# A change to a kernel

A Trainium2 kernel in raw Bass. Each change is traced through the code before it is run; then its result is given, and at the end why.

## The inputs

From the reference program:

~~~python
D_MODEL = 2048
BATCH = 1
SEQ = 256
DEPTH = 1
HEAD_DIM = 128
MIX_WIDTH = D_MODEL
A_WIDTH = MIX_WIDTH // 2
B_WIDTH = MIX_WIDTH - A_WIDTH
A_HEADS = A_WIDTH // HEAD_DIM
B_SUB_DIM = HEAD_DIM // 2
B_HEADS = B_WIDTH // (2 * B_SUB_DIM)
B_VDIM = 2 * B_SUB_DIM
IN_WIDTH = 3 * A_WIDTH + 3 * B_WIDTH
D_FF = 5632
ROPE_THETA = 500000.0
ROPE_FRACTION = 4
DILATED_PATTERNS = ((128, 1), (512, 4), (2048, 16))
Q_BLOCK = 128
EPS = 1e-6
kernel_name = "hybrid_dilated_diff_macaron_block"
_drawn_inputs = setup_inputs
def setup_inputs(seed: int = 0) -> dict:
    key = jax.random.key(seed)
    ks = jax.random.split(key, 20)
    f32 = jnp.float32
    def nrm(k, shape, scale):
        return jax.random.normal(k, shape, f32) * scale
    def gain(k, shape):
        return 1.0 + 0.02 * jax.random.normal(k, shape, f32)
    return {
        "x": jax.random.normal(ks[0], (BATCH, SEQ, D_MODEL), f32),
        "ffn1_norm": gain(ks[1], (DEPTH, D_MODEL)),
        "ffn1_w_in": nrm(ks[2], (DEPTH, D_MODEL, 2 * D_FF), D_MODEL ** -0.5),
        "ffn1_w_out": nrm(ks[3], (DEPTH, D_FF, D_MODEL), D_FF ** -0.5),
        "mix_norm": gain(ks[4], (DEPTH, D_MODEL)),
        "w_in": nrm(ks[5], (DEPTH, D_MODEL, IN_WIDTH), D_MODEL ** -0.5),
        "a_q_norm": gain(ks[6], (DEPTH, HEAD_DIM)),
        "a_k_norm": gain(ks[7], (DEPTH, HEAD_DIM)),
        "b_q_norm": gain(ks[8], (DEPTH, B_SUB_DIM)),
        "b_k_norm": gain(ks[9], (DEPTH, B_SUB_DIM)),
        "lambda_q1": nrm(ks[10], (DEPTH, B_SUB_DIM), 0.1),
        "lambda_k1": nrm(ks[11], (DEPTH, B_SUB_DIM), 0.1),
        "lambda_q2": nrm(ks[12], (DEPTH, B_SUB_DIM), 0.1),
        "lambda_k2": nrm(ks[13], (DEPTH, B_SUB_DIM), 0.1),
        "a_out_norm": gain(ks[14], (DEPTH, HEAD_DIM)),
        "b_out_norm": gain(ks[15], (DEPTH, B_VDIM)),
        "w_out": nrm(ks[16], (DEPTH, MIX_WIDTH, D_MODEL), MIX_WIDTH ** -0.5),
        "ffn2_norm": gain(ks[17], (DEPTH, D_MODEL)),
        "ffn2_w_in": nrm(ks[18], (DEPTH, D_MODEL, 2 * D_FF), D_MODEL ** -0.5),
        "ffn2_w_out": nrm(ks[19], (DEPTH, D_FF, D_MODEL), D_FF ** -0.5),
    }
def setup_inputs(seed=0):
    import zlib
    import numpy as np
    out = dict(_drawn_inputs(seed))
    spreads = {}
    factors = {'ffn1_norm': 4.724,
     'a_q_norm': 5.378,
     'a_k_norm': 5.477,
     'b_q_norm': 6.316,
     'b_k_norm': 5.483,
     'lambda_q1': 200.0,
     'a_out_norm': 99.676,
     'b_out_norm': 123.568,
     'ffn2_norm': 26.12,
     'lambda_q2': 59.568,
     'lambda_k2': 26.12}
    for name, (base, spread) in spreads.items():
        noise = np.random.default_rng([zlib.crc32(name.encode()), seed]).standard_normal(out[name].shape)
        drawn = base * np.exp(spread * noise) if base else spread * noise
        out[name] = __import__('jax').numpy.asarray(drawn.astype(out[name].dtype))
    for name, factor in factors.items():
        out[name] = (out[name] * factor).astype(out[name].dtype)
    return out
~~~

## The kernel

This version passes the check below. Parts that the changes do not touch are left out, as marked.

~~~python
from contextlib import ExitStack
import numpy as np
import concourse.bass as bass
from concourse import mybir
ALU = mybir.AluOpType
ACT = mybir.ActivationFunctionType
F32 = mybir.dt.float32
F32R = mybir.dt.float32r
I32 = mybir.dt.int32
AX_X = mybir.AxisListType.X
P = 128
SEQ = 256
TT = SEQ // P
D = 2048
FF = 5632
HD = 128
SUB = 64
NC = 512
KT = 4
KD = D // P
KF = FF // P
EPS = 1e-6
ROPE_THETA = 500000.0
PATTERNS = ((128, 1), (512, 4), (2048, 16))
SCALE_A = HD ** -0.5
SCALE_B = SUB ** -0.5
LAMBDA_INIT = 0.8 - 0.6 * float(np.exp(-0.3 * 0))
MASKED = -1e30
ROOT_MAGIC = 0x5F3759DF
RAW = 4
RING = 4
UK = 2
PARTS_D = [KT] * (KD // KT)
PARTS_F = [KT] * 8 + [3] * 4
assert sum(PARTS_F) == KF and len(PARTS_F) % RAW == 0
UNITS_D, UNITS_F = 2 * len(PARTS_D), 2 * len(PARTS_F)
FFN_ITERS = FF // NC
HEADS_C = NC // HD
GROUP_AT = (2, 3, 0, 1)
GROUPS = len(GROUP_AT)
IN_UNITS = 20
IN_PIECES = ((0, 0), (0, 1), (0, 2), (0, 3), (1, 3), (1, 0), (1, 1), (1, 2))
IN_FREED = (2, 4, 6, 11, 13, 15, 17, 20)
IN_RAW = ((0, 0, 2), (0, 2, 2), (1, 0, 2), (1, 2, 2), (2, 0, 2), (2, 2, 2),
          (3, 0, 2), (3, 0, 2), (3, 2, 2), (3, 0, 2), (3, 2, 2), (4, 2, 2), (4, 0, 2),
          (5, 0, 2), (5, 2, 2), (6, 0, 2), (6, 2, 2), (7, 0, 2), (7, 2, 1), (7, 3, 1))
P1, P5, P2, P6, P4, P3, P7 = range(6, 13)
SUM_OF = {P5: 1, P7: 2, P6: 3, P4: 4}
assert len(IN_RAW) == IN_UNITS and IN_UNITS % RING == 0
B_GROUPS = 2
HEADS = GROUPS * HEADS_C
B_HEADS = B_GROUPS * HEADS_C
SEG = 3 * len(PARTS_D)
N_IN, N_OUT, N_QKV, N_PROJ = FFN_ITERS * 8, 4 * len(PARTS_F), GROUPS * SEG, 4 * len(PARTS_D)
PROJ_ORDER = [(c, j) for j in range(3) for c in (0, 1)] + [(2, 0), (2, 1), (2, 2), (0, 3), (1, 3), (2, 3)] + [(3, j) for j in range(4)]
PROJ_BANK = (0, 1, 2, 1)
PIECE = np.cumsum([0, N_IN, N_OUT, N_QKV, N_PROJ, N_IN, N_OUT]).tolist()
UNIT = np.cumsum([0, FFN_ITERS * IN_UNITS, 2 * N_OUT, 2 * N_QKV, 2 * N_PROJ, FFN_ITERS * IN_UNITS, 2 * N_OUT]).tolist()
READS = np.cumsum([[0, 0, 0], [FFN_ITERS, 0, 0], [2, 2, 0], [6, 6, 0], [1, 2, 1], [FFN_ITERS, 0, 0], [2, 2, 0]], axis=0).tolist()
IN1, OUT1, QKV, PROJ, IN2, OUT2 = range(6)
ROWS = np.cumsum([0, 4, FFN_ITERS, 4, 4, 4, FFN_ITERS]).tolist()
R_NORM1, R_FFN1, R_NORMX, R_MIX, R_NORM2, R_FFN2 = range(6)
TAIL = (0, 1, 1, 1, 1, 1, 2, 1, 1, 1, 1, 1, 1, 1, 2)
assert len(TAIL) == SEG + 3 and sum(TAIL) <= 2 * PROJ_ORDER.index((0, 3))
assert sum(TAIL[:SEG - 1]) <= 2 * PROJ_ORDER.index((2, 0))
XG_TURN = {21: 0, 24: 1, 27: 2}
XG_UPDATE = {23: 0, 25: 1, 27: 2, 35: 3}
XG_SQUARE = {24: 0, 26: 1, 29: 2}
# ... lines 69 to 79 left out
    return np.ascontiguousarray(np.concatenate(parts, axis=1))
N_CONST = P + TT * SEQ + 2 * TT * 16 + 2 * TT * 8
def hybrid_layer_kernel(nc, x, ffn1_norm, ffn1_w_in, ffn1_w_out, mix_norm, w_in, a_q_norm, a_k_norm, b_q_norm,
# ... lines 83 to 86 left out
    def tiled(w):
        return w[0].rearrange("(c p) n -> p c n", p=P)
    with ExitStack() as ctx:
        def sb(name, shape, dt=F32, stack=ctx):
            return stack.enter_context(nc.sbuf_tensor(name, shape, dt))
        def sem(name):
            return ctx.enter_context(nc.semaphore(name))
        x_sb = sb("x_sb", [P, TT, D])
        rows = sb("rows", [P, 2, TT, NC])
# ... lines 96 to 99 left out
        h_hi = sb("h_hi", [P, KD, SEQ], F32R)
        h_lo = sb("h_lo", [P, KD, SEQ], F32R)
# ... lines 102 to 107 left out
        sumsq = sb("sumsq", [P, TT, 4])
        rstd = sb("rstd", [P, TT])
        lam = sb("lam", [P, 4])
        root = sb("root", [P, 48])
        with ExitStack() as hidden:
            act_hi = sb("act_hi", [P, KF, SEQ], F32R, hidden)
            act_lo = sb("act_lo", [P, KF, SEQ], F32R, hidden)
# ... lines 115 to 137 left out
        acc = [ctx.enter_context(nc.psum_tensor(f"acc{i}", [P, TT, NC], F32)) for i in range(2)]
        turn = [ctx.enter_context(nc.psum_tensor(f"turn{i}", [P, TT * NC], F32)) for i in range(2)]
# ... lines 140 to 151 left out
        for half in (16, 8):
# ... lines 153 to 161 left out
        raw_landed = [sem(f"raw_landed{i}") for i in range(RAW)]
        hi_ready = sem("hi_ready")
        lo_ready = sem("lo_ready")
        units_used = sem("units_used")
        bank_free = [sem(f"bank_free{i}") for i in range(3)]
        rows_ready = sem("rows_ready")
        rows_turned = sem("rows_turned")
        turn_hi = sem("turn_hi")
        turn_split = sem("turn_split")
# ... lines 171 to 177 left out
        s_ready = sem("s_ready")
        sum_ready = sem("sum_ready")
        partial_copied = sem("partial_copied")
        partial_added = sem("partial_added")
        up_ready = sem("up_ready")
        gated = sem("gated")
# ... lines 184 to 205 left out
        def wait_read(eng, stage, q):
            b, before = place(stage, q)
            eng.wait_ge(bank_free[b], READS[stage][b] + before + 1)
# ... lines 209 to 214 left out
        def tail():
            return [(SEG * (GROUPS - 1) + i, sum(TAIL[:i]), count) for i, count in enumerate(TAIL)]
        xg_at = [1, 0, 1, 0]
        block = ctx.enter_context(nc.Block())
        @block.sync
        def _(sp):
            def load(src, col, k0, count, slot, freed=None):
                if freed is not None:
                    sp.wait_ge(lo_ready, freed)
                sp.dma_start(w_raw[:, slot % RAW, 0:count, :],
                             src[:, k0:k0 + count, bass.ds(col, NC)]).then_inc(raw_landed[slot % RAW], 16)
            def load_chunk(src, col, parts, stage, p0, first=0):
                for j in range(first, len(parts)):
                    load(src, col, sum(parts[:j]), parts[j], j, 2 * (p0 + j - RAW + 1) + UNIT[stage])
            def load_in(src, s_in, i, first=0):
                for n in range(first, len(IN_PIECES)):
                    half, piece = IN_PIECES[n]
                    if n >= RAW:
                        freed = i * IN_UNITS + (UNIT[s_in] + IN_FREED[n - RAW])
                    elif isinstance(i, int) and i == 0:
                        freed = UNIT[s_in] + 2 * (n - RAW + 1)
                    else:
                        freed = i * IN_UNITS + (UNIT[s_in] - IN_UNITS + IN_FREED[n + RAW])
                    load(src, i * NC + half * FF, piece * KT, KT, n, freed)
            def ffn(w1, w2, s_in, s_out, gain):
                gate_up = tiled(w1)
                if s_in == IN2:
                    load_in(gate_up, s_in, 0)
                with sp.Fori(1, FFN_ITERS) as i:
                    load_in(gate_up, s_in, i)
                down = tiled(w2)
                for j in range(RAW):
                    load(down, 0, sum(PARTS_F[:j]), PARTS_F[j], j, UNIT[s_out] - IN_UNITS + IN_FREED[j + RAW])
                if gain is not None:
                    sp.wait_ge(units_used, UNIT[s_out] - IN_UNITS + P7 + 1)
                    sp.dma_start(gain_row[:, :], gain.to_broadcast([P, D])).then_inc(gain_landed, 16)
                load_chunk(down, 0, PARTS_F, s_out, 0, RAW)
                with sp.Fori(1, 4) as n:
                    load_chunk(down, n * NC, PARTS_F, s_out, n * len(PARTS_F))
# ... lines 254 to 264 left out
                sp.dma_start(dst, gain.to_broadcast([P, gain.shape[1]])).then_inc(const_landed, 16)
            for n, vec in enumerate((lambda_q1, lambda_k1, lambda_q2, lambda_k2)):
                sp.dma_start(lam_in[:, n, :], vec.to_broadcast([P, SUB])).then_inc(const_landed, 16)
            load_in(gate_up1, IN1, 0, RAW)
            ffn(ffn1_w_in, ffn1_w_out, IN1, OUT1, mix_norm)
            qkv_w = tiled(w_in)
            for g in range(GROUPS):
# ... lines 272 to 286 left out
        def _(pe):
# ... lines 288 to 298 left out
            def chunk(parts, u0, vs, lhs, bank, split=None):
                for v in vs:
                    if split is not None and v % 2 == 0:
                        pe.wait_ge(turn_split, split + v // 2 + 1)
                    k0, count = unit_k(parts, v)
                    unit(u0 + v, v % RING, k0, count, lhs, bank, v == 0, v == 2 * len(parts) - 1)
            def bank_wait(stage, b, uses):
                if not isinstance(uses, int) or READS[stage][b] + uses:
                    pe.wait_ge(bank_free[b], uses + READS[stage][b])
            def turn_rows(r, buf, split, pair=None):
                pair = buf if pair is None else pair
                pe.wait_ge(rows_ready, r + 1)
                if split is not None:
                    pe.wait_ge(turn_split, split)
                for k in range(4):
                    for t in range(TT):
                        mm = nc.tensor.transpose(turn4[pair][:, k, t * P:(t + 1) * P],
                                                 rows[:, buf, t, k * P:(k + 1) * P], ident)
                mm.then_inc(rows_turned, 1)
            h, act = (h_hi, h_lo), (act_hi, act_lo)
            def in_unit(u0, v, k0, count, bank, start, stop):
                unit(u0 + v, v % RING, k0, count, h, bank, start, stop)
            def form(u0, v, lhs, o, start, stop):
                pe.wait_ge(lo_ready, u0 + v + 1)
                hi, lo = lhs
                for kk in range(UK):
                    nc.tensor.matmul(o, hi[:, kk, :], w_hi[:, v % RING, kk, :], start=start and kk == 0, stop=False)
                    nc.tensor.matmul(o, hi[:, kk, :], w_lo[:, v % RING, kk, :], start=False, stop=False)
                    mm = nc.tensor.matmul(o, lo[:, kk, :], w_hi[:, v % RING, kk, :], start=False,
                                          stop=stop and kk == UK - 1)
                mm.then_inc(units_used, 1)
            def block_of(k0, t):
                return tuple(a[:, k0:k0 + UK, t * P:(t + 1) * P] for a in h)
            def sum_of(n):
                return s_hi[:, n - 1], s_lo[:, n - 1]
            def hidden(s_in, i, r0, n, first):
                u0 = i * IN_UNITS + UNIT[s_in]
                bank_wait(s_in, 0, i)
                for v in range(4):
                    if first and v % 2 == 0:
                        pe.wait_ge(turn_split, r0 - 4 + v // 2 + 1)
                    in_unit(u0, v, 2 * v, UK, 0, v == 0, False)
                    if first and s_in == IN1 and v == 0:
                        turn_rows(r0 - 2, xg_at[2], r0 - 3)
                turn_rows(i + (r0 - 1), 0, i + (r0 - 1))
                if first:
                    pe.wait_ge(turn_split, r0 - 1)
                for v in range(4, 6):
                    in_unit(u0, v, 2 * v, UK, 0, False, False)
                if first:
                    pe.wait_ge(turn_split, r0)
                    if s_in == IN2:
                        pe.wait_ge(bank_free[2], READS[s_in][2])
                if n or not first:
                    pe.wait_ge(partial_copied, i * 3 + 3 * FFN_ITERS * n)
                form(u0, P1, block_of(KD - 4, 0), partial[0], True, True)
                if first:
                    pe.wait_ge(s_ready, n + 1)
                if n or not first:
                    pe.wait_ge(partial_added, i + FFN_ITERS * n)
                form(u0, P5, sum_of(1), partial[1], True, True)
                form(u0, P2, block_of(KD - 2, 0), banks[0][:, 0, :], False, True)
                pe.wait_ge(partial_copied, i * 3 + (3 * FFN_ITERS * n + 1))
                form(u0, P6, sum_of(2), partial[0], True, True)
                form(u0, P4, block_of(KD - 2, 1), banks[0][:, 1, :], False, True)
                if first:
                    bank_wait(s_in, 1, 0)
                else:
                    pe.wait_ge(rows_ready, i + r0)
                form(u0, P3, sum_of(4), banks[1][:, 0, :], True, False)
                pe.wait_ge(partial_copied, i * 3 + (3 * FFN_ITERS * n + 2))
                form(u0, P7, sum_of(3), partial[0], True, True)
                for v in range(P7 + 1, IN_UNITS):
                    k0 = 2 * (v - P7 - 1) if v < IN_UNITS - 1 else KD - 5
                    count = IN_RAW[v][2]
                    pe.wait_ge(lo_ready, u0 + v + 1)
                    for kk in range(count):
                        for t in range(TT):
                            hi, lo = (a[:, k0 + kk, t * P:(t + 1) * P] for a in h)
                            o = banks[1][:, t, :]
                            begun = t == 0 or v > P7 + 1 or kk > 0
                            nc.tensor.matmul(o, hi, w_hi[:, v % RING, kk, :], start=not begun, stop=False)
                            nc.tensor.matmul(o, hi, w_lo[:, v % RING, kk, :], start=False, stop=False)
                            mm = nc.tensor.matmul(o, lo, w_hi[:, v % RING, kk, :], start=False,
                                                  stop=v == IN_UNITS - 1 and kk == count - 1)
                    mm.then_inc(units_used, 1)
            def down(s_out, i, r0, turns):
                for b in range(2):
                    u0 = i * (2 * UNITS_F) + UNIT[s_out] + b * UNITS_F
                    bank_wait(s_out, b, i)
                    chunk(PARTS_F, u0, range(4), act, b)
                    if b < turns:
                        r = i * 2 + (r0 + FFN_ITERS - 1 + b)
                        turn_rows(r, b, r - b)
                    chunk(PARTS_F, u0, range(4, 20), act, b)
                    pe.wait_ge(turn_split, r0 + FFN_ITERS)
                    chunk(PARTS_F, u0, range(20, UNITS_F), act, b)
            def ffn(s_in, s_out, r0, n, final):
                hidden(s_in, 0, r0, n, True)
                with pe.Fori(1, FFN_ITERS) as i:
                    hidden(s_in, i, r0, n, False)
                if final:
                    down(s_out, 0, r0, 1)
                    down(s_out, 1, r0, 0)
                else:
                    with pe.Fori(0, 2) as i:
                        down(s_out, i, r0, 2)
# ... lines 406 to 508 left out
        def _(act):
            def split_hi(stage, first, last, parts):
                for v in range(first, last):
                    u = UNIT[stage] + v
                    count = unit_k(parts, v % (2 * len(parts)))[1]
                    act.wait_ge(raw_landed[v // 2 % RAW], (PIECE[stage] // RAW + v // 2 // RAW + 1) * 16)
                    if u >= RING:
                        act.wait_ge(units_used, u - RING + 1)
                    k0 = v % 2 * UK
                    nc.scalar.activation(w_hi[:, v % RING, 0:count, :], w_raw[:, v // 2 % RAW, k0:k0 + count, :],
                                         ACT.Copy).then_inc(hi_ready, 1)
            def split_in_hi(s_in, i, n, first, last):
                for v in range(first, last):
                    later, w = divmod(v, IN_UNITS)
                    piece, k0, count = IN_RAW[w]
                    if w in SUM_OF:
                        act.wait_ge(sum_ready, i * 4 + (4 * FFN_ITERS * n + SUM_OF[w]))
                    else:
                        act.wait_ge(raw_landed[piece % RAW],
                                    i * 32 + (PIECE[s_in] // RAW + 2 * later + piece // RAW + 1) * 16)
                    if not isinstance(i, int) or UNIT[s_in] + v >= RING:
                        act.wait_ge(units_used, i * IN_UNITS + (UNIT[s_in] + v - RING + 1))
                    nc.scalar.activation(w_hi[:, v % RING, 0:count, :], w_raw[:, piece % RAW, k0:k0 + count, :],
                                         ACT.Copy).then_inc(hi_ready, 1)
            def turn_split_hi(r, dst, k, pair):
                act.wait_ge(rows_turned, r + 1)
                nc.scalar.activation(dst[:, bass.ds(k, 4), :], turn4[pair], ACT.Copy).then_inc(turn_hi, 1)
            def square_x(n, c):
                for t in range(TT):
                    before = 2 * (4 * n + c) + t
                    if before:
                        act.wait_ge(x_squared, before)
                    nc.scalar.activation(dump[:, :], x_sb[:, t, c * NC:(c + 1) * NC],
                                         ACT.Square, accum_out=sumsq[:, t, c:c + 1]).then_inc(x_squared, 1)
            def copy_partial(s_in, i):
                act.wait_ge(units_used, i * IN_UNITS + (UNIT[s_in] + P1 + 1))
                nc.scalar.activation(rows[:, 0, 0, :], partial[0], ACT.Copy).then_inc(partial_copied, 1)
            def silu(s_in, i):
                act.wait_ge(bank_free[0], i + (READS[s_in][0] + 1))
                for t in range(TT):
                    s = nc.scalar.activation(rows[:, 0, t, :], rows[:, 0, t, :], ACT.Silu, scale=rstd[:, t:t + 1])
                s.then_inc(gated, 1)
            def hidden(s_in, i, n):
                split_in_hi(s_in, i, n, 8, 10)
                copy_partial(s_in, i)
                split_in_hi(s_in, i, n, 10, 18)
                silu(s_in, i)
                split_in_hi(s_in, i, n, 18, 24)
            def ffn(s_in, s_out, r0, n, updated, final):
                split_in_hi(s_in, 0, n, 4, 6)
                updated()
                square_x(2 * n, 3)
                split_in_hi(s_in, 0, n, 6, 7)
                act.wait_ge(rows_turned, r0)
                nc.scalar.activation(rows[:, 1, 0, :].rearrange("p (k s) -> p k s", s=SEQ), turn4[0][:, 0:UK, :],
                                     ACT.Copy).then_inc(half_copied, 1)
                turn_split_hi(r0 - 1, h_hi, 12, 0)
                act.wait_ge(s_raw_ready, n + 1)
                nc.scalar.activation(s_hi[:, :, :, :].rearrange("p f k s -> p (f k s)"),
                                     rows[:, 0, :, :].rearrange("p t n -> p (t n)"), ACT.Copy).then_inc(s_hi_ready, 1)
                split_in_hi(s_in, 0, n, 7, 8)
                act.wait_ge(s_ready, n + 1)
                act.wait_ge(rstd_ready, 2 * n + 1)
                hidden(s_in, 0, n)
                with act.Fori(1, FFN_ITERS) as i:
                    split_in_hi(s_in, i, n, 4, 8)
                    turn_split_hi(i + (r0 - 1), act_hi, i * 4 - 4, 0)
                    hidden(s_in, i, n)
                for c in range(4):
                    first = c * UNITS_F
                    split_hi(s_out, first + 4, first + 6, PARTS_F)
                    if c and not final:
                        wait_read(act, s_out, c - 1)
                        square_x(2 * n + 1, c - 1)
                    split_hi(s_out, first + 6, first + 8, PARTS_F)
                    r = r0 + FFN_ITERS - 1 + c
                    if c == 0:
                        turn_split_hi(r, act_hi, KF - 4, 0)
                    elif not final:
                        turn_split_hi(r, h_hi, 4 * (c - 1), xg_at[c - 1])
                    last = first + UNITS_F if final and c == 3 else first + UNITS_F + 4
                    split_hi(s_out, first + 8, last, PARTS_F)
# ... lines 591 to 666 left out
            act.dma_start(cst[:, 0:P], consts[:, 0:P]).then_inc(ident_landed, 16)
            for c in range(2):
                turn_split_hi(ROWS[R_NORM1] + c, h_hi, 4 * c, xg_at[c])
                split_in_hi(IN1, 0, 0, c, c + 1)
            for c in range(2):
                act.wait_ge(x_landed[c], 32)
                square_x(0, c)
            split_in_hi(IN1, 0, 0, 2, 3)
            turn_split_hi(ROWS[R_NORM1] + 2, h_hi, 8, xg_at[2])
            split_in_hi(IN1, 0, 0, 3, 4)
            act.wait_ge(x_landed[2], 32)
            square_x(0, 2)
            ffn(IN1, OUT1, ROWS[R_FFN1], 0, lambda: act.wait_ge(x_landed[3], 32), False)
# ... lines 680 to 712 left out
        def _(dve):
            chain = [0]
            def link(ins):
                chain[0] += 1
                ins.then_inc(dve_chain, 1)
                dve.wait_ge(dve_chain, chain[0])
            def split_lo(stage, first, last, parts):
                for v in range(first, last):
                    count = unit_k(parts, v % (2 * len(parts)))[1]
                    dve.wait_ge(hi_ready, UNIT[stage] + v + 1)
                    k0 = v % 2 * UK
                    nc.vector.tensor_tensor(w_lo[:, v % RING, 0:count, :], w_raw[:, v // 2 % RAW, k0:k0 + count, :],
                                            w_hi[:, v % RING, 0:count, :].bitcast(F32),
                                            ALU.subtract).then_inc(lo_ready, 1)
            def split_in_lo(s_in, i, first, last):
                for v in range(first, last):
                    piece, k0, count = IN_RAW[v % IN_UNITS]
                    dve.wait_ge(hi_ready, i * IN_UNITS + (UNIT[s_in] + v + 1))
                    nc.vector.tensor_tensor(w_lo[:, v % RING, 0:count, :], w_raw[:, piece % RAW, k0:k0 + count, :],
                                            w_hi[:, v % RING, 0:count, :].bitcast(F32),
                                            ALU.subtract).then_inc(lo_ready, 1)
            def weight_sum(o, a, b, op):
                nc.vector.tensor_tensor(o, a, b, op).then_inc(sum_ready, 1)
            def turn_split_lo(r, dst_hi, dst_lo, k, pair):
                dve.wait_ge(turn_hi, r + 1)
                nc.vector.tensor_tensor(dst_lo[:, bass.ds(k, 4), :], turn4[pair],
                                        dst_hi[:, bass.ds(k, 4), :].bitcast(F32),
                                        ALU.subtract).then_inc(turn_split, 1)
# ... lines 741 to 755 left out
            def norm_factor(n):
                dve.wait_ge(x_squared, 8 * (n + 1))
                link(nc.vector.tensor_reduce(rstd[:, :], sumsq[:, :, :], AX_X, ALU.add))
                inverse_root(rstd[:, :], rstd[:, :], D, rstd_ready, n + 1)
# ... lines 760 to 765 left out
                                        ALU.mult).then_inc(rows_ready, 1)
            def add(o, psum, other):
                return nc.vector.tensor_tensor(o, psum, other, ALU.add)
            def hidden(s_in, i, n, turned):
                g_0, g_1 = (w_raw[:, 3, k:k + UK, :] for k in (0, UK))
                u_0, u_1 = (w_raw[:, 0, k:k + UK, :] for k in (0, UK))
                sums = i * 4 + 4 * FFN_ITERS * n
                copies = i * 3 + 3 * FFN_ITERS * n
                split_in_lo(s_in, i, 4, 7)
                dve.wait_ge(raw_landed[0], i * 32 + (PIECE[s_in] // RAW + 2) * 16)
                weight_sum(g_0, u_0, g_0, ALU.subtract)
                weight_sum(u_0, u_1, u_0, ALU.subtract)
                turned()
                split_in_lo(s_in, i, 7, 8)
                weight_sum(g_0, u_1, g_0, ALU.subtract)
                split_in_lo(s_in, i, 8, 9)
                dve.wait_ge(sum_ready, sums + 3)
                weight_sum(g_1, g_1, g_0, ALU.subtract)
                split_in_lo(s_in, i, 9, 13)
                dve.wait_ge(units_used, i * IN_UNITS + (UNIT[s_in] + P6 + 1))
                dve.wait_ge(partial_copied, copies + 1)
                add(rows[:, 1, 0, :], partial[0], rows[:, 0, 0, :]).then_inc(partial_copied, 1)
                split_in_lo(s_in, i, 13, 16)
                dve.wait_ge(units_used, i * IN_UNITS + (UNIT[s_in] + P7 + 1))
                dve.wait_ge(partial_copied, copies + 2)
                add(rows[:, 0, 1, :], partial[0], rows[:, 1, 0, :]).then_inc(partial_copied, 1)
                add(rows[:, 1, 0, :], partial[1], rows[:, 1, 0, :])
                split_in_lo(s_in, i, 16, 17)
                dve.wait_ge(partial_copied, copies + 3)
                add(rows[:, 1, 1, :], partial[1], rows[:, 0, 1, :]).then_inc(partial_added, 1)
                dve.wait_ge(partial_added, i + (FFN_ITERS * n + 1))
                add(rows[:, 0, :, :], acc[0][:, :, :], rows[:, 0, :, :]).then_inc(bank_free[0], 1)
                split_in_lo(s_in, i, 17, 24)
                dve.wait_ge(units_used, i * IN_UNITS + (UNIT[s_in] + IN_UNITS))
                add(rows[:, 1, :, :], acc[1][:, :, :], rows[:, 1, :, :]).then_inc(up_ready, 1)
                dve.wait_ge(up_ready, i + (FFN_ITERS * n + 1))
                dve.wait_ge(gated, i + (FFN_ITERS * n + 1))
                for t in range(TT):
                    s = nc.vector.scalar_tensor_tensor(rows[:, 0, t, :], rows[:, 1, t, :], rstd[:, t:t + 1],
                                                       rows[:, 0, t, :], ALU.mult, ALU.mult)
                s.then_inc(rows_ready, 1)
            def activation_sums(n, r):
                x_1 = rows[:, 1, 0, :].rearrange("p (k s) -> p k s", s=SEQ)
                a_11, a_21 = x_1[:, :, 0:P], x_1[:, :, P:2 * P]
                a_12, a_22 = turn4[0][:, UK:2 * UK, 0:P], turn4[0][:, UK:2 * UK, P:2 * P]
                sums = rows[:, 0, :, :].rearrange("p t (g k s) -> p (t g) k s", g=2, k=UK)
                dve.wait_ge(half_copied, n + 1)
                dve.wait_ge(turn_hi, r)
                link(nc.vector.tensor_tensor(sums[:, 0], a_22, a_21, ALU.add))
                nc.vector.tensor_tensor(sums[:, 2], a_11, a_21, ALU.subtract)
                link(nc.vector.tensor_tensor(sums[:, 1], sums[:, 0], a_11, ALU.subtract))
                nc.vector.tensor_tensor(sums[:, 3], a_12, sums[:, 1], ALU.subtract).then_inc(s_raw_ready, 1)
            def split_sums(n):
                dve.wait_ge(s_hi_ready, n + 1)
                nc.vector.tensor_tensor(s_lo[:, :, :, :].rearrange("p f k s -> p (f k s)"),
                                        rows[:, 0, :, :].rearrange("p t n -> p (t n)"),
                                        s_hi[:, :, :, :].rearrange("p f k s -> p (f k s)").bitcast(F32),
                                        ALU.subtract).then_inc(s_ready, 1)
# ... lines 824 to 829 left out
                s.then_inc(bank_free[bank], 1)
                wait_read(dve, stage, c)
            def ffn(s_in, s_out, r0, n, final):
                def first_turned():
                    activation_sums(n, r0)
                    turn_split_lo(r0 - 1, h_hi, h_lo, 12, 0)
                    split_sums(n)
                    norm_factor(2 * n)
                    if n == 0:
                        lambda_sums()
                hidden(s_in, 0, n, first_turned)
                with dve.Fori(1, FFN_ITERS) as i:
                    hidden(s_in, i, n, lambda: turn_split_lo(i + (r0 - 1), act_hi, act_lo, i * 4 - 4, 0))
                for c in range(4):
                    first = c * UNITS_F
                    split_lo(s_out, first + 4, first + 8, PARTS_F)
                    r = r0 + FFN_ITERS - 1 + c
                    if c == 0:
                        turn_split_lo(r, act_hi, act_lo, KF - 4, 0)
                    elif not final:
                        turn_split_lo(r, h_hi, h_lo, 4 * (c - 1), xg_at[c - 1])
                    last = first + UNITS_F if final and c == 3 else first + UNITS_F + 4
                    split_lo(s_out, first + 8, last, PARTS_F)
                    update_x(s_out, c, UNITS_F * (c + 1), 0.5)
                    if not final:
                        if c == 0:
                            dve.wait_ge(gain_landed, 16)
                        gain_x(r + 1, c, r)
            def lambda_sums():
                dve.wait_ge(const_landed, 16 * 11)
                pairs = lam_in[:, :, :].rearrange("p (n two) d -> p n two d", two=2)
                link(nc.vector.tensor_tensor(lam_prod[:, :, :], pairs[:, :, 0, :], pairs[:, :, 1, :], ALU.mult))
                nc.vector.tensor_reduce(lam[:, 0:2], lam_prod[:, :, :], AX_X, ALU.add).then_inc(lam_sums, 1)
                link(nc.vector.tensor_scalar(g_bo, g_bo, 1.0 - LAMBDA_INIT, None, ALU.mult))
# ... lines 864 to 946 left out
                gain_x(ROWS[R_NORM1] + c, c, 0)
            for c in range(3):
                if c == 2:
                    split_in_lo(IN1, 0, 2, 3)
                turn_split_lo(ROWS[R_NORM1] + c, h_hi, h_lo, 4 * c, xg_at[c])
                if c:
                    dve.wait_ge(x_landed[c + 1], 32)
                    gain_x(ROWS[R_NORM1] + c + 1, c + 1, c)
                if c < 2:
                    split_in_lo(IN1, 0, c, c + 1)
            split_in_lo(IN1, 0, 3, 4)
            ffn(IN1, OUT1, ROWS[R_FFN1], 0, False)
            for g in range(GROUPS):
                for j in range(SEG):
# ... lines 961 to 1000 left out
            def link(ins):
                chain[0] += 1
                ins.then_inc(pool_chain, 1)
                pool.wait_ge(pool_chain, chain[0])
# ... lines 1005 to 1023 left out
_INS = ["x", "ffn1_norm", "ffn1_w_in", "ffn1_w_out", "mix_norm", "w_in", "a_q_norm", "a_k_norm", "b_q_norm",
        "b_k_norm", "lambda_q1", "lambda_k1", "lambda_q2", "lambda_k2", "a_out_norm", "b_out_norm", "w_out",
        "ffn2_norm", "ffn2_w_in", "ffn2_w_out"]
def kernel(**inputs):
# ... lines 1028 to 1032 left out
    args = [nc.dram_tensor(n, a.shape, mybir.dt.from_np(a.dtype), kind="ExternalInput").ap()
            for n, a in arrays.items()]
    out = nc.dram_tensor("out_y", (1, SEQ, D), F32, kind="ExternalOutput").ap()
# ... lines 1036 to 1039 left out
~~~

## The check

Each version is built for the chip and then run in the instruction-level simulator with its race detector on. The run must end, and the outputs must be finite and agree with the reference within bounds. A version can fail by a data race, a semaphore race, a deadlock, NaN or inf, wrong values, a read of memory that it has not written, or a refusal by the build. The simulator fills memory that was never written with NaN and refuses most reads of bytes that still belong to an earlier tile.

## Change 1, to the kernel above

~~~diff
--- before.py
+++ after.py
@@ -39,8 +39,10 @@
 GROUP_AT = (2, 3, 0, 1)
 GROUPS = len(GROUP_AT)
 IN_UNITS = 20
+IN_LOOPS = FFN_ITERS - 1
+IN_FIRST = 16
 IN_PIECES = ((0, 0), (0, 1), (0, 2), (0, 3), (1, 3), (1, 0), (1, 1), (1, 2))
-IN_FREED = (2, 4, 6, 11, 13, 15, 17, 20)
+IN_FREED = (2, 4, 6, 11, 14, 16, 18, 20)
 IN_RAW = ((0, 0, 2), (0, 2, 2), (1, 0, 2), (1, 2, 2), (2, 0, 2), (2, 2, 2),
           (3, 0, 2), (3, 0, 2), (3, 2, 2), (3, 0, 2), (3, 2, 2), (4, 2, 2), (4, 0, 2),
           (5, 0, 2), (5, 2, 2), (6, 0, 2), (6, 2, 2), (7, 0, 2), (7, 2, 1), (7, 3, 1))
@@ -55,7 +57,8 @@
 PROJ_ORDER = [(c, j) for j in range(3) for c in (0, 1)] + [(2, 0), (2, 1), (2, 2), (0, 3), (1, 3), (2, 3)] + [(3, j) for j in range(4)]
 PROJ_BANK = (0, 1, 2, 1)
 PIECE = np.cumsum([0, N_IN, N_OUT, N_QKV, N_PROJ, N_IN, N_OUT]).tolist()
-UNIT = np.cumsum([0, FFN_ITERS * IN_UNITS, 2 * N_OUT, 2 * N_QKV, 2 * N_PROJ, FFN_ITERS * IN_UNITS, 2 * N_OUT]).tolist()
+UNITS_IN = IN_FIRST + IN_LOOPS * IN_UNITS
+UNIT = np.cumsum([0, UNITS_IN, 2 * N_OUT, 2 * N_QKV, 2 * N_PROJ, UNITS_IN, 2 * N_OUT]).tolist()
 READS = np.cumsum([[0, 0, 0], [FFN_ITERS, 0, 0], [2, 2, 0], [6, 6, 0], [1, 2, 1], [FFN_ITERS, 0, 0], [2, 2, 0]], axis=0).tolist()
 IN1, OUT1, QKV, PROJ, IN2, OUT2 = range(6)
 ROWS = np.cumsum([0, 4, FFN_ITERS, 4, 4, 4, FFN_ITERS]).tolist()
@@ -108,7 +111,7 @@
         sumsq = sb("sumsq", [P, TT, 4])
         rstd = sb("rstd", [P, TT])
         lam = sb("lam", [P, 4])
-        root = sb("root", [P, 48])
+        root = sb("root", [P, 56])
         with ExitStack() as hidden:
             act_hi = sb("act_hi", [P, KF, SEQ], F32R, hidden)
             act_lo = sb("act_lo", [P, KF, SEQ], F32R, hidden)
@@ -226,21 +229,22 @@
             def load_chunk(src, col, parts, stage, p0, first=0):
                 for j in range(first, len(parts)):
                     load(src, col, sum(parts[:j]), parts[j], j, 2 * (p0 + j - RAW + 1) + UNIT[stage])
-            def load_in(src, s_in, i, first=0):
-                for n in range(first, len(IN_PIECES)):
-                    half, piece = IN_PIECES[n]
+            def load_first(src, s_in, first=0):
+                for n in range(first, 2 * len(PARTS_D)):
+                    load(src, n // len(PARTS_D) * FF, n % len(PARTS_D) * KT, KT, n, UNIT[s_in] + 2 * (n - RAW + 1))
+            def load_in(src, s_in, i):
+                base = UNIT[s_in] + IN_FIRST
+                for n, (half, piece) in enumerate(IN_PIECES):
                     if n >= RAW:
-                        freed = i * IN_UNITS + (UNIT[s_in] + IN_FREED[n - RAW])
-                    elif isinstance(i, int) and i == 0:
-                        freed = UNIT[s_in] + 2 * (n - RAW + 1)
+                        freed = i * IN_UNITS + (base + IN_FREED[n - RAW])
                     else:
-                        freed = i * IN_UNITS + (UNIT[s_in] - IN_UNITS + IN_FREED[n + RAW])
-                    load(src, i * NC + half * FF, piece * KT, KT, n, freed)
+                        freed = i * IN_UNITS + (base - IN_UNITS + IN_FREED[n + RAW])
+                    load(src, i * NC + (NC + half * FF), piece * KT, KT, n, freed)
             def ffn(w1, w2, s_in, s_out, gain):
                 gate_up = tiled(w1)
                 if s_in == IN2:
-                    load_in(gate_up, s_in, 0)
-                with sp.Fori(1, FFN_ITERS) as i:
+                    load_first(gate_up, s_in)
+                with sp.Fori(0, IN_LOOPS) as i:
                     load_in(gate_up, s_in, i)
                 down = tiled(w2)
                 for j in range(RAW):
@@ -265,7 +269,7 @@
                 sp.dma_start(dst, gain.to_broadcast([P, gain.shape[1]])).then_inc(const_landed, 16)
             for n, vec in enumerate((lambda_q1, lambda_k1, lambda_q2, lambda_k2)):
                 sp.dma_start(lam_in[:, n, :], vec.to_broadcast([P, SUB])).then_inc(const_landed, 16)
-            load_in(gate_up1, IN1, 0, RAW)
+            load_first(gate_up1, IN1, RAW)
             ffn(ffn1_w_in, ffn1_w_out, IN1, OUT1, mix_norm)
             qkv_w = tiled(w_in)
             for g in range(GROUPS):
@@ -331,42 +335,39 @@
                 return tuple(a[:, k0:k0 + UK, t * P:(t + 1) * P] for a in h)
             def sum_of(n):
                 return s_hi[:, n - 1], s_lo[:, n - 1]
-            def hidden(s_in, i, r0, n, first):
-                u0 = i * IN_UNITS + UNIT[s_in]
-                bank_wait(s_in, 0, i)
+            def hidden_first(s_in, r0):
+                u0 = UNIT[s_in]
+                bank_wait(s_in, 0, 0)
+                if s_in == IN1:
+                    chunk(PARTS_D, u0, range(1), h, 0, r0 - 4)
+                    turn_rows(r0 - 2, xg_at[2], r0 - 3)
+                    chunk(PARTS_D, u0, range(1, 4), h, 0, r0 - 4)
+                else:
+                    chunk(PARTS_D, u0, range(4), h, 0, r0 - 4)
+                turn_rows(r0 - 1, 0, r0 - 1)
+                chunk(PARTS_D, u0, range(4, 8), h, 0, r0 - 4)
+                bank_wait(s_in, 1, 0)
+                chunk(PARTS_D, u0 + 8, range(8), h, 1)
+            def hidden(s_in, i, r0, n):
+                u0 = i * IN_UNITS + (UNIT[s_in] + IN_FIRST)
+                copies = i * 3 + 3 * IN_LOOPS * n
+                bank_wait(s_in, 0, i + 1)
                 for v in range(4):
-                    if first and v % 2 == 0:
-                        pe.wait_ge(turn_split, r0 - 4 + v // 2 + 1)
                     in_unit(u0, v, 2 * v, UK, 0, v == 0, False)
-                    if first and s_in == IN1 and v == 0:
-                        turn_rows(r0 - 2, xg_at[2], r0 - 3)
-                turn_rows(i + (r0 - 1), 0, i + (r0 - 1))
-                if first:
-                    pe.wait_ge(turn_split, r0 - 1)
+                pe.wait_ge(s_ready, n + 1)
+                turn_rows(i + r0, 0, i + r0)
                 for v in range(4, 6):
                     in_unit(u0, v, 2 * v, UK, 0, False, False)
-                if first:
-                    pe.wait_ge(turn_split, r0)
-                    if s_in == IN2:
-                        pe.wait_ge(bank_free[2], READS[s_in][2])
-                if n or not first:
-                    pe.wait_ge(partial_copied, i * 3 + 3 * FFN_ITERS * n)
+                if s_in == IN2:
+                    pe.wait_ge(bank_free[2], READS[s_in][2])
                 form(u0, P1, block_of(KD - 4, 0), partial[0], True, True)
-                if first:
-                    pe.wait_ge(s_ready, n + 1)
-                if n or not first:
-                    pe.wait_ge(partial_added, i + FFN_ITERS * n)
                 form(u0, P5, sum_of(1), partial[1], True, True)
                 form(u0, P2, block_of(KD - 2, 0), banks[0][:, 0, :], False, True)
-                pe.wait_ge(partial_copied, i * 3 + (3 * FFN_ITERS * n + 1))
+                pe.wait_ge(partial_copied, copies + 1)
                 form(u0, P6, sum_of(2), partial[0], True, True)
                 form(u0, P4, block_of(KD - 2, 1), banks[0][:, 1, :], False, True)
-                if first:
-                    bank_wait(s_in, 1, 0)
-                else:
-                    pe.wait_ge(rows_ready, i + r0)
                 form(u0, P3, sum_of(4), banks[1][:, 0, :], True, False)
-                pe.wait_ge(partial_copied, i * 3 + (3 * FFN_ITERS * n + 2))
+                pe.wait_ge(partial_copied, copies + 2)
                 form(u0, P7, sum_of(3), partial[0], True, True)
                 for v in range(P7 + 1, IN_UNITS):
                     k0 = 2 * (v - P7 - 1) if v < IN_UNITS - 1 else KD - 5
@@ -394,9 +395,9 @@
                     pe.wait_ge(turn_split, r0 + FFN_ITERS)
                     chunk(PARTS_F, u0, range(20, UNITS_F), act, b)
             def ffn(s_in, s_out, r0, n, final):
-                hidden(s_in, 0, r0, n, True)
-                with pe.Fori(1, FFN_ITERS) as i:
-                    hidden(s_in, i, r0, n, False)
+                hidden_first(s_in, r0)
+                with pe.Fori(0, IN_LOOPS) as i:
+                    hidden(s_in, i, r0, n)
                 if final:
                     down(s_out, 0, r0, 1)
                     down(s_out, 1, r0, 0)
@@ -522,12 +523,11 @@
                     later, w = divmod(v, IN_UNITS)
                     piece, k0, count = IN_RAW[w]
                     if w in SUM_OF:
-                        act.wait_ge(sum_ready, i * 4 + (4 * FFN_ITERS * n + SUM_OF[w]))
+                        act.wait_ge(sum_ready, i * 4 + (4 * IN_LOOPS * n + SUM_OF[w]))
                     else:
                         act.wait_ge(raw_landed[piece % RAW],
-                                    i * 32 + (PIECE[s_in] // RAW + 2 * later + piece // RAW + 1) * 16)
-                    if not isinstance(i, int) or UNIT[s_in] + v >= RING:
-                        act.wait_ge(units_used, i * IN_UNITS + (UNIT[s_in] + v - RING + 1))
+                                    i * 32 + (PIECE[s_in] // RAW + 2 * later + piece // RAW + 3) * 16)
+                    act.wait_ge(units_used, i * IN_UNITS + (UNIT[s_in] + IN_FIRST + v - RING + 1))
                     nc.scalar.activation(w_hi[:, v % RING, 0:count, :], w_raw[:, piece % RAW, k0:k0 + count, :],
                                          ACT.Copy).then_inc(hi_ready, 1)
             def turn_split_hi(r, dst, k, pair):
@@ -541,10 +541,10 @@
                     nc.scalar.activation(dump[:, :], x_sb[:, t, c * NC:(c + 1) * NC],
                                          ACT.Square, accum_out=sumsq[:, t, c:c + 1]).then_inc(x_squared, 1)
             def copy_partial(s_in, i):
-                act.wait_ge(units_used, i * IN_UNITS + (UNIT[s_in] + P1 + 1))
+                act.wait_ge(units_used, i * IN_UNITS + (UNIT[s_in] + IN_FIRST + P1 + 1))
                 nc.scalar.activation(rows[:, 0, 0, :], partial[0], ACT.Copy).then_inc(partial_copied, 1)
             def silu(s_in, i):
-                act.wait_ge(bank_free[0], i + (READS[s_in][0] + 1))
+                act.wait_ge(bank_free[0], i + (READS[s_in][0] + 2))
                 for t in range(TT):
                     s = nc.scalar.activation(rows[:, 0, t, :], rows[:, 0, t, :], ACT.Silu, scale=rstd[:, t:t + 1])
                 s.then_inc(gated, 1)
@@ -555,24 +555,30 @@
                 silu(s_in, i)
                 split_in_hi(s_in, i, n, 18, 24)
             def ffn(s_in, s_out, r0, n, updated, final):
-                split_in_hi(s_in, 0, n, 4, 6)
+                split_hi(s_in, 4, 6, PARTS_D)
                 updated()
                 square_x(2 * n, 3)
-                split_in_hi(s_in, 0, n, 6, 7)
-                act.wait_ge(rows_turned, r0)
+                split_hi(s_in, 6, 8, PARTS_D)
+                turn_split_hi(r0 - 1, h_hi, 12, 0)
+                split_hi(s_in, 8, 9, PARTS_D)
+                act.wait_ge(turn_split, r0)
                 nc.scalar.activation(rows[:, 1, 0, :].rearrange("p (k s) -> p k s", s=SEQ), turn4[0][:, 0:UK, :],
                                      ACT.Copy).then_inc(half_copied, 1)
-                turn_split_hi(r0 - 1, h_hi, 12, 0)
+                split_hi(s_in, 9, 10, PARTS_D)
                 act.wait_ge(s_raw_ready, n + 1)
                 nc.scalar.activation(s_hi[:, :, :, :].rearrange("p f k s -> p (f k s)"),
                                      rows[:, 0, :, :].rearrange("p t n -> p (t n)"), ACT.Copy).then_inc(s_hi_ready, 1)
-                split_in_hi(s_in, 0, n, 7, 8)
+                split_hi(s_in, 10, 12, PARTS_D)
                 act.wait_ge(s_ready, n + 1)
                 act.wait_ge(rstd_ready, 2 * n + 1)
-                hidden(s_in, 0, n)
-                with act.Fori(1, FFN_ITERS) as i:
+                act.wait_ge(units_used, UNIT[s_in] + UNITS_D)
+                for t in range(TT):
+                    s = nc.scalar.activation(rows[:, 0, t, :], acc[0][:, t, :], ACT.Silu, scale=rstd[:, t:t + 1])
+                s.then_inc(bank_free[0], 1)
+                split_hi(s_in, 12, 20, PARTS_D)
+                with act.Fori(0, IN_LOOPS) as i:
                     split_in_hi(s_in, i, n, 4, 8)
-                    turn_split_hi(i + (r0 - 1), act_hi, i * 4 - 4, 0)
+                    turn_split_hi(i + r0, act_hi, i * 4, 0)
                     hidden(s_in, i, n)
                 for c in range(4):
                     first = c * UNITS_F
@@ -667,13 +673,13 @@
             act.dma_start(cst[:, 0:P], consts[:, 0:P]).then_inc(ident_landed, 16)
             for c in range(2):
                 turn_split_hi(ROWS[R_NORM1] + c, h_hi, 4 * c, xg_at[c])
-                split_in_hi(IN1, 0, 0, c, c + 1)
+                split_hi(IN1, c, c + 1, PARTS_D)
             for c in range(2):
                 act.wait_ge(x_landed[c], 32)
                 square_x(0, c)
-            split_in_hi(IN1, 0, 0, 2, 3)
+            split_hi(IN1, 2, 3, PARTS_D)
             turn_split_hi(ROWS[R_NORM1] + 2, h_hi, 8, xg_at[2])
-            split_in_hi(IN1, 0, 0, 3, 4)
+            split_hi(IN1, 3, 4, PARTS_D)
             act.wait_ge(x_landed[2], 32)
             square_x(0, 2)
             ffn(IN1, OUT1, ROWS[R_FFN1], 0, lambda: act.wait_ge(x_landed[3], 32), False)
@@ -727,7 +733,7 @@
             def split_in_lo(s_in, i, first, last):
                 for v in range(first, last):
                     piece, k0, count = IN_RAW[v % IN_UNITS]
-                    dve.wait_ge(hi_ready, i * IN_UNITS + (UNIT[s_in] + v + 1))
+                    dve.wait_ge(hi_ready, i * IN_UNITS + (UNIT[s_in] + IN_FIRST + v + 1))
                     nc.vector.tensor_tensor(w_lo[:, v % RING, 0:count, :], w_raw[:, piece % RAW, k0:k0 + count, :],
                                             w_hi[:, v % RING, 0:count, :].bitcast(F32),
                                             ALU.subtract).then_inc(lo_ready, 1)
@@ -766,51 +772,52 @@
                                         ALU.mult).then_inc(rows_ready, 1)
             def add(o, psum, other):
                 return nc.vector.tensor_tensor(o, psum, other, ALU.add)
-            def hidden(s_in, i, n, turned):
+            def hidden(s_in, i, n, r):
+                u0 = UNIT[s_in] + IN_FIRST
                 g_0, g_1 = (w_raw[:, 3, k:k + UK, :] for k in (0, UK))
                 u_0, u_1 = (w_raw[:, 0, k:k + UK, :] for k in (0, UK))
-                sums = i * 4 + 4 * FFN_ITERS * n
-                copies = i * 3 + 3 * FFN_ITERS * n
+                sums = i * 4 + 4 * IN_LOOPS * n
+                copies = i * 3 + 3 * IN_LOOPS * n
+                done = i + (IN_LOOPS * n + 1)
                 split_in_lo(s_in, i, 4, 7)
-                dve.wait_ge(raw_landed[0], i * 32 + (PIECE[s_in] // RAW + 2) * 16)
+                dve.wait_ge(raw_landed[0], i * 32 + (PIECE[s_in] // RAW + 4) * 16)
                 weight_sum(g_0, u_0, g_0, ALU.subtract)
                 weight_sum(u_0, u_1, u_0, ALU.subtract)
-                turned()
+                turn_split_lo(r, act_hi, act_lo, i * 4, 0)
                 split_in_lo(s_in, i, 7, 8)
                 weight_sum(g_0, u_1, g_0, ALU.subtract)
                 split_in_lo(s_in, i, 8, 9)
                 dve.wait_ge(sum_ready, sums + 3)
                 weight_sum(g_1, g_1, g_0, ALU.subtract)
                 split_in_lo(s_in, i, 9, 13)
-                dve.wait_ge(units_used, i * IN_UNITS + (UNIT[s_in] + P6 + 1))
+                dve.wait_ge(units_used, i * IN_UNITS + (u0 + P6 + 1))
                 dve.wait_ge(partial_copied, copies + 1)
                 add(rows[:, 1, 0, :], partial[0], rows[:, 0, 0, :]).then_inc(partial_copied, 1)
                 split_in_lo(s_in, i, 13, 16)
-                dve.wait_ge(units_used, i * IN_UNITS + (UNIT[s_in] + P7 + 1))
+                dve.wait_ge(units_used, i * IN_UNITS + (u0 + P7 + 1))
                 dve.wait_ge(partial_copied, copies + 2)
                 add(rows[:, 0, 1, :], partial[0], rows[:, 1, 0, :]).then_inc(partial_copied, 1)
                 add(rows[:, 1, 0, :], partial[1], rows[:, 1, 0, :])
                 split_in_lo(s_in, i, 16, 17)
                 dve.wait_ge(partial_copied, copies + 3)
                 add(rows[:, 1, 1, :], partial[1], rows[:, 0, 1, :]).then_inc(partial_added, 1)
-                dve.wait_ge(partial_added, i + (FFN_ITERS * n + 1))
+                dve.wait_ge(partial_added, done)
                 add(rows[:, 0, :, :], acc[0][:, :, :], rows[:, 0, :, :]).then_inc(bank_free[0], 1)
                 split_in_lo(s_in, i, 17, 24)
-                dve.wait_ge(units_used, i * IN_UNITS + (UNIT[s_in] + IN_UNITS))
+                dve.wait_ge(units_used, i * IN_UNITS + (u0 + IN_UNITS))
                 add(rows[:, 1, :, :], acc[1][:, :, :], rows[:, 1, :, :]).then_inc(up_ready, 1)
-                dve.wait_ge(up_ready, i + (FFN_ITERS * n + 1))
-                dve.wait_ge(gated, i + (FFN_ITERS * n + 1))
+                dve.wait_ge(up_ready, done)
+                dve.wait_ge(gated, done)
                 for t in range(TT):
                     s = nc.vector.scalar_tensor_tensor(rows[:, 0, t, :], rows[:, 1, t, :], rstd[:, t:t + 1],
                                                        rows[:, 0, t, :], ALU.mult, ALU.mult)
                 s.then_inc(rows_ready, 1)
-            def activation_sums(n, r):
+            def activation_sums(n):
                 x_1 = rows[:, 1, 0, :].rearrange("p (k s) -> p k s", s=SEQ)
                 a_11, a_21 = x_1[:, :, 0:P], x_1[:, :, P:2 * P]
                 a_12, a_22 = turn4[0][:, UK:2 * UK, 0:P], turn4[0][:, UK:2 * UK, P:2 * P]
                 sums = rows[:, 0, :, :].rearrange("p t (g k s) -> p (t g) k s", g=2, k=UK)
                 dve.wait_ge(half_copied, n + 1)
-                dve.wait_ge(turn_hi, r)
                 link(nc.vector.tensor_tensor(sums[:, 0], a_22, a_21, ALU.add))
                 nc.vector.tensor_tensor(sums[:, 2], a_11, a_21, ALU.subtract)
                 link(nc.vector.tensor_tensor(sums[:, 1], sums[:, 0], a_11, ALU.subtract))
@@ -830,16 +837,24 @@
                 s.then_inc(bank_free[bank], 1)
                 wait_read(dve, stage, c)
             def ffn(s_in, s_out, r0, n, final):
-                def first_turned():
-                    activation_sums(n, r0)
-                    turn_split_lo(r0 - 1, h_hi, h_lo, 12, 0)
-                    split_sums(n)
-                    norm_factor(2 * n)
-                    if n == 0:
-                        lambda_sums()
-                hidden(s_in, 0, n, first_turned)
-                with dve.Fori(1, FFN_ITERS) as i:
-                    hidden(s_in, i, n, lambda: turn_split_lo(i + (r0 - 1), act_hi, act_lo, i * 4 - 4, 0))
+                split_lo(s_in, 4, 8, PARTS_D)
+                turn_split_lo(r0 - 1, h_hi, h_lo, 12, 0)
+                norm_factor(2 * n)
+                split_lo(s_in, 8, 9, PARTS_D)
+                activation_sums(n)
+                split_lo(s_in, 9, 10, PARTS_D)
+                split_sums(n)
+                split_lo(s_in, 10, 20, PARTS_D)
+                if n == 0:
+                    lambda_sums()
+                dve.wait_ge(bank_free[0], READS[s_in][0] + 1)
+                dve.wait_ge(units_used, UNIT[s_in] + 2 * UNITS_D)
+                for t in range(TT):
+                    s = nc.vector.scalar_tensor_tensor(rows[:, 0, t, :], acc[1][:, t, :], rstd[:, t:t + 1],
+                                                       rows[:, 0, t, :], ALU.mult, ALU.mult)
+                s.then_inc(rows_ready, 1)
+                with dve.Fori(0, IN_LOOPS) as i:
+                    hidden(s_in, i, n, i + r0)
                 for c in range(4):
                     first = c * UNITS_F
                     split_lo(s_out, first + 4, first + 8, PARTS_F)
@@ -947,14 +962,14 @@
                 gain_x(ROWS[R_NORM1] + c, c, 0)
             for c in range(3):
                 if c == 2:
-                    split_in_lo(IN1, 0, 2, 3)
+                    split_lo(IN1, 2, 3, PARTS_D)
                 turn_split_lo(ROWS[R_NORM1] + c, h_hi, h_lo, 4 * c, xg_at[c])
                 if c:
                     dve.wait_ge(x_landed[c + 1], 32)
                     gain_x(ROWS[R_NORM1] + c + 1, c + 1, c)
                 if c < 2:
-                    split_in_lo(IN1, 0, c, c + 1)
-            split_in_lo(IN1, 0, 3, 4)
+                    split_lo(IN1, c, c + 1, PARTS_D)
+            split_lo(IN1, 3, 4, PARTS_D)
             ffn(IN1, OUT1, ROWS[R_FFN1], 0, False)
             for g in range(GROUPS):
                 for j in range(SEG):
~~~

### Trace

1. The diff, in order.
   - Constants: `IN_LOOPS` = 10, `IN_FIRST` = 16, a changed `IN_FREED`, and `UNITS_IN` = 16 + 200 = 216 in place of 220.
   - `root` grows by 8 columns (32 bytes per partition).
   - SP: `load_first` handles the first column block, and `load_in` handles ten looped blocks into `w_raw`.
   - TensorE: `hidden_first` is a plain matmul into `acc[0]` then `acc[1]`. `hidden` serves only loop trips, with several waits removed.
   - ScalarE: `split_hi` for units 0..19, new positions for `half_copied` and `s_hi`, a Silu straight from `acc[0]`, and shifted counts.
   - VectorE: `split_lo` for units 0..19, moved sums, norm and lambda work, a direct gate from `acc[1]`, and shifted counts.
   - Start-up: units 0..3 use the plain splits.

2. Unit numbering. The first block has 8 gate and 8 up units, and each loop trip has 20. `split_hi(s_in, 12, 20, PARTS_D)` goes four past the block, so is the format right for loop units 0..3? Unit 16 uses `w_raw` slot 16//2%4 = 0 and ring 0; units 17, 18 and 19 use slots 0, 1, 1 with k0 = 2, 0, 2. `IN_RAW` starts (0,0,2), (0,2,2), (1,0,2), (1,2,2). These agree. 216 is a multiple of 4, so the ring positions hold in the stages that follow.

3. Landing counts. `N_IN` stays 88 pieces, 22 per slot. Unit 16 waits for (PIECE//4 + 8//4 + 1)*16, the third landing. `split_in_hi` at i = 0 for piece 2 waits for +3, and for piece 4 for +4; VectorE's `(PIECE[s_in] // RAW + 4) * 16` agrees. At i = 9 with `later` = 1 the count is 18 + 2 + 3 = 23, the first landing of the down weights.

4. Does any load overwrite a slot too early? `load_first` n = 4 waits for lo 2 and n = 7 for lo 8. In `load_in` at i = 0 the base is UNIT+16, so n = 0..3 wait for UNIT+10, 12, 14, 16. Those are exactly the last units on pieces 4..7 of the first block. In a looped trip the last users of pieces 4, 5, 6 are units 12, 14, 16, needing 13, 15, 17; the new 14, 16, 18 only wait longer. Unit 20 needs piece 0, freed at lo 14, and unit 22 needs piece 1, freed at lo 16, so no cycle arises. The columns are `i * NC + (NC + half * FF)`: block 1 at i = 0 and block 10 at i = 9.

5. TensorE's first block. Take r0 = 4 for IN1. `chunk` with split 0 waits for `turn_split` 1, 2, 3, 4 at v = 0, 2, 4, 6, covering each four columns of `h`. Row turns 2 and 3 remain after units 0 and 3. The bank-1 chunk starts with v = 0 and stops at v = 7, so the accumulation opens and closes. The body of `unit` is left out, but its call form is unchanged.

6. Could the three engines deadlock in the first block?
   - ScalarE splits 4..7, turns row 3 after TensorE transposes it, then splits unit 8, which needs `units_used` 5. Unit 4 needs `turn_split` 3 (issued by VectorE during start-up) and lo 5.
   - ScalarE next waits for `turn_split` r0. VectorE supplies that right after lo 7, needing only `turn_hi` r0, already posted.
   - VectorE's `norm_factor` needs 8 squares, all issued by ScalarE before split 6.
   - VectorE splits unit 8 and waits for `half_copied`; ScalarE posts it without needing the sums.
   - ScalarE splits unit 9 and waits for `s_raw_ready`, which VectorE posts before its lo 9. `s_hi_ready` and `s_ready` follow in turn.
   - Units 10 and 11 need `units_used` 7 and 8, for which `h` is complete.
   - Unit 19 needs `units_used` 16, reachable through lo 16.
   
   No cycle appears.

7. PSUM in `turn[0]`. `activation_sums` lost `dve.wait_ge(turn_hi, r)`. Can it collide with ScalarE? `turn_split_lo` now runs earlier and waits for `turn_hi` itself. ScalarE's half copy waits for `turn_split` r0, and VectorE then waits for `half_copied`. Accesses to that buffer alternate. TensorE's next transpose into it is guarded by `pe.wait_ge(s_ready, n + 1)` and by `rows_ready` r0+1, both after the sums. `turn_split` alone would not have covered that read.

8. `rows`. The half copy overwrites `rows[:, 1, 0]`, whose transpose precedes `turn_split` r0. Sums go into `rows[:, 0]` after row 3 was transposed. ScalarE's Silu overwrites `rows[:, 0]` after `s_ready`, hence after both splits have read it. VectorE's gate waits for `bank_free[0]` READS+1 and `units_used` UNIT+16 before reading both. The loop's `copy_partial` waits for unit P1, behind the transposes of `rows[:, 0]`; the Trainium skill says matmuls complete in program order.

9. PSUM accumulators. ScalarE reads `acc[0]` after `units_used` UNIT+8 while TensorE fills `acc[1]`, distinct 4 KiB pairs of banks. Loop trip 0 waits with `bank_wait(s_in, 0, i + 1)` before rewriting `acc[0]`. VectorE's read of `acc[1]` has no `bank_free[1]` increment; is the first `P3` write ordered? `turn_rows(i + r0, 0, i + r0)` waits for `rows_ready` r0+i+1, posted by that gate's last instruction, before any form unit. It closes.

10. Removed waits for `partial_copied` and `partial_added` before P1 and P5. In trip i > 0, `rows_ready` r0+i+1 comes after VectorE waited for its own `partial_copied` copies+3 and `partial_added`. So both partial buffers are read before TensorE rewrites them. In the second FFN, trip 0 is later still. The middle waits become `copies + 1` and `copies + 2` with 3*10*n, matching thirty posts per FFN.

11. Semaphore races. `bank_free[0]` now has a ScalarE post followed by ten VectorE posts. VectorE waits for READS+1 before its first, and ScalarE's post follows `units_used`, behind TensorE's `bank_wait`. The total is 11, as in `READS`. `silu` waits i+READS+2, reached by VectorE's own trip-i post. `gated`, `up_ready` and `sum_ready` count loop trips only, all with `IN_LOOPS`. `partial_copied` posts of successive trips are separated by the `rows_ready` chain.

12. Row numbers: the first gate posts r0+1 and trips post up to r0+11. Trip i turns r0+i into columns 4i..4i+3; the last is 36..39, and the unchanged output stage puts r0+10 at `KF - 4` = 40. Nothing of `act_hi` is missed.

13. `rstd` in VectorE's first gate: ScalarE's post on `bank_free[0]` follows its `rstd_ready` wait, so the value has landed. Operands of the new Silu and gate are fp32 with one PSUM tensor, legal by the Trainium skill's PSUM rules.

14. Split of IN2's first four units, the views of `root` and the body of `inverse_root` are left out; the piece format at the IN2 boundary is unchanged. Growth of 32 bytes is small.

15. Weighing. No fault was found. The riskiest access is the first loop trip's rewriting of `turn[0]` and `acc[1]`; it is closed by `s_ready` together with `rows_ready` r0+1. The arithmetic forms a plain first block with the same weights, so values should agree. The forecast is a pass, with the remaining doubt in the unseen lines.

Verdict before the run: it passes the check (chance of passing: 85 in 100).

### Result

The version passed the check. It also gave the right result on a Trainium2 chip.

## Why change 1 passed

A near version deadlocked:

~~~text
DeadlockException: Deadlock detected!
simulate(): machine quiescent with 43 timeline(s) still parked — deadlock:
  core 0 I-5818: parked on SemWait { wait: SyncWait { sync_type: semaphore, id: 107, ant_name: Some("raw_landed0"), wait_mode: sem_ge_imm, wait_value: Some(48), wait_reg: None }, receive_overhead_ns: 4 }
  core 0 I-763: parked on SemWait { wait: SyncWait { sync_type: semaphore, id: 112, ant_name: Some("lo_ready"), wait_mode: sem_ge_imm, wait_value: Some(1), wait_reg: None }, receive_overhead_ns: 29 }
[cut]
~~~

From that version to this one:

~~~diff
--- before.py
+++ after.py
@@ -674,11 +674,11 @@
             for c in range(2):
                 turn_split_hi(ROWS[R_NORM1] + c, h_hi, 4 * c, xg_at[c])
-                split_in_hi(IN1, 0, 0, c, c + 1)
+                split_hi(IN1, c, c + 1, PARTS_D)
             for c in range(2):
                 act.wait_ge(x_landed[c], 32)
                 square_x(0, c)
-            split_in_hi(IN1, 0, 0, 2, 3)
+            split_hi(IN1, 2, 3, PARTS_D)
             turn_split_hi(ROWS[R_NORM1] + 2, h_hi, 8, xg_at[2])
-            split_in_hi(IN1, 0, 0, 3, 4)
+            split_hi(IN1, 3, 4, PARTS_D)
             act.wait_ge(x_landed[2], 32)
             square_x(0, 2)
@@ -963,5 +963,5 @@
             for c in range(3):
                 if c == 2:
-                    split_in_lo(IN1, 0, 2, 3)
+                    split_lo(IN1, 2, 3, PARTS_D)
                 turn_split_lo(ROWS[R_NORM1] + c, h_hi, h_lo, 4 * c, xg_at[c])
                 if c:
@@ -969,6 +969,6 @@
                     gain_x(ROWS[R_NORM1] + c + 1, c + 1, c)
                 if c < 2:
-                    split_in_lo(IN1, 0, c, c + 1)
-            split_in_lo(IN1, 0, 3, 4)
+                    split_lo(IN1, c, c + 1, PARTS_D)
+            split_lo(IN1, 3, 4, PARTS_D)
             ffn(IN1, OUT1, ROWS[R_FFN1], 0, False)
             for g in range(GROUPS):
~~~

The easiest place to break was start-up. The change rebased `split_in_hi` to count loop trips only: its landing wait went from `+ 1` to `+ 3`, and its `units_used` wait lost the guard. For unit 0 at `i` = 0 it would ask for `(0 + 0 + 0 + 3) * 16` = 48 on `raw_landed[0]`, the third landing on slot 0.

That landing comes from `load_in`, whose first load waits for `lo_ready` 10. SP does not even get that far: `load_first` issues piece 4 only after `lo_ready` 2. VectorE raises `lo_ready` only after `hi_ready`, which ScalarE never posts. The cycle is closed.

The near version kept those calls at start-up, and its message shows exactly `raw_landed0` parked at 48. The instruction parked on `lo_ready` 1 is likely TensorE's first unit; the body of `unit` is left out. The near `split_in_lo` would also have asked for `hi_ready` 17.

The passing lines `split_hi(IN1, c, c + 1, PARTS_D)` and its siblings ask for 16, the first landing, and skip `units_used` below `RING`; `split_lo` asks for `hi_ready` 1 at unit 0. In the earlier kernel `+ 1` and the guard made `split_in_hi` fit unit 0. The deciding rule, that a wait must be reachable from increments not behind it, comes from the code and the message.

The trace in hindsight. The forecast was right, mainly through step 6, which walked the first block without finding a cycle, and steps 7 to 10 on the removed waits.

Step 6 began at unit 4, so it never recounted units 0 to 3, where the near version hung. Step 3 had the `+ 3` but did not apply it to unit 0.

One step is false in part: step 11, "behind TensorE's `bank_wait`". For IN1, `READS` 0 plus `uses` 0 is 0, so no wait is emitted there; no earlier post exists on `bank_free[0]`, and the conclusion stands.

Steps 5 and 14 rested on left-out lines (`unit`, IN2's first four units, `inverse_root`); the pass settles these doubts for the simulated run, and the chip run gave the right result.

To carry over. When a shared helper's semaphore counts are rebased because a first block was peeled off a loop, recompute the wait of the very first call at every remaining call site, including start-up code outside the stage function.
